# A change to a kernel

A Trainium2 kernel in Tile. Each change is traced through the code before it is run; then its result is given, and at the end why.

## The inputs

From the reference program:

~~~python
D_MODEL = 1024
BATCH = 1
SEQ = 128
DEPTH = 2
DEC_BATCH = 1
DEC_SEQ = 512
PAST_LEN = 128
GRID_W = 64
RET_HEADS = 8
RET_DK = 64
RET_DV = 64
RET_QK = RET_HEADS * RET_DK
RET_WIDTH = RET_HEADS * RET_DV
RET_CHUNK = 128
RET_DECAY_OFFSET = 5.0
MLA_HEADS = 8
MLA_NOPE = 64
MLA_ROPE = 32
MLA_V = 64
MLA_WIDTH = MLA_HEADS * MLA_V
Q_RANK = 256
KV_RANK = 128
D_MIX = RET_WIDTH + MLA_WIDTH
IN_COLS = 2 * RET_QK + 2 * RET_WIDTH + Q_RANK + KV_RANK + MLA_ROPE
D_FF = ((8 * D_MODEL // 3 + 255) // 256) * 256
N_MOD = 6
ROPE_BASE = 10000.0
ATTN_BLOCK = 128
EPS = 1e-6
kernel_name = 'hybrid_retention_mla_diffusion_step'
_drawn_inputs = setup_inputs
def setup_inputs(seed: int = 0) -> dict:
    key = jax.random.key(seed)
    keys = jax.random.split(key, 32)
    def nrm(i, shape, scale):
        return jax.random.normal(keys[i], shape, jnp.float32) * scale
    def gain(i, shape):
        return 1.0 + 0.05 * jax.random.normal(keys[i], shape, jnp.float32)
    decay_base = RET_DECAY_OFFSET + jnp.arange(RET_HEADS, dtype=jnp.float32)
    st_shape = (DEC_BATCH, DEPTH, RET_HEADS, RET_DK, RET_DV)
    return {
        'x_prompt': nrm(0, (BATCH, SEQ, D_MODEL), 1.0),
        'x_sample': nrm(1, (DEC_BATCH, DEC_SEQ, D_MODEL), 1.0),
        'cache_ckv': nrm(2, (DEC_BATCH, DEPTH, PAST_LEN, KV_RANK), 1.0),
        'cache_krope': nrm(3, (DEC_BATCH, DEPTH, PAST_LEN, MLA_ROPE), 1.0),
        'state_ret_fwd': nrm(4, st_shape, 0.5),
        'state_ret_bwd': nrm(5, st_shape, 0.5),
        'c': nrm(6, (DEC_BATCH, D_MODEL), 1.0),
        'c_ctx': nrm(7, (D_MODEL,), 1.0),
        'w_mod': nrm(8, (DEPTH, D_MODEL, N_MOD * D_MODEL), 0.5 * D_MODEL ** -0.5),
        'b_mod': nrm(9, (DEPTH, N_MOD * D_MODEL), 0.02),
        'g_norm_mix': gain(10, (DEPTH, D_MODEL)),
        'g_norm_ffn': gain(11, (DEPTH, D_MODEL)),
        'w_in': nrm(12, (DEPTH, D_MODEL, IN_COLS), D_MODEL ** -0.5),
        'g_q_a': gain(13, (DEPTH, Q_RANK)),
        'w_q_b': nrm(14, (DEPTH, Q_RANK, MLA_HEADS * (MLA_NOPE + MLA_ROPE)), Q_RANK ** -0.5),
        'g_kv_a': gain(15, (DEPTH, KV_RANK)),
        'w_kv_b': nrm(16, (DEPTH, KV_RANK, MLA_HEADS * (MLA_NOPE + MLA_V)), KV_RANK ** -0.5),
        'g_qn': gain(17, (DEPTH, MLA_NOPE)),
        'g_qr': gain(18, (DEPTH, MLA_ROPE)),
        'g_kn': gain(19, (DEPTH, MLA_NOPE)),
        'g_kr': gain(20, (DEPTH, MLA_ROPE)),
        'ret_p_fwd': decay_base + nrm(21, (DEPTH, RET_HEADS), 0.1),
        'ret_p_bwd': decay_base + nrm(22, (DEPTH, RET_HEADS), 0.1),
        'g_ret_gn': gain(23, (DEPTH, RET_WIDTH)),
        'b_ret_gn': nrm(24, (DEPTH, RET_WIDTH), 0.02),
        'w_o': nrm(25, (DEPTH, D_MIX, D_MODEL), D_MIX ** -0.5),
        'w_ffn_in': nrm(26, (DEPTH, D_MODEL, 2 * D_FF), D_MODEL ** -0.5),
        'w_ffn_out': nrm(27, (DEPTH, D_FF, D_MODEL), D_FF ** -0.5),
    }
def setup_inputs(seed=0):
    import zlib
    import numpy as np
    out = dict(_drawn_inputs(seed))
    spreads = {}
    factors = {'cache_ckv': 6.494,
     'cache_krope': 8.0,
     'state_ret_fwd': 3.18,
     'state_ret_bwd': 3.065,
     'g_norm_ffn': 2.885,
     'g_q_a': 8.0,
     'g_qn': 8.0,
     'g_qr': 8.0,
     'g_kn': 8.0,
     'g_ret_gn': 6.182,
     'b_ret_gn': 8.0}
    for name, (base, spread) in spreads.items():
        noise = np.random.default_rng([zlib.crc32(name.encode()), seed]).standard_normal(out[name].shape)
        drawn = base * np.exp(spread * noise) if base else spread * noise
        out[name] = __import__('jax').numpy.asarray(drawn.astype(out[name].dtype))
    for name, factor in factors.items():
        out[name] = (out[name] * factor).astype(out[name].dtype)
    return out
~~~

## The kernel

This version passes the check below. Parts that the changes do not touch are left out, as marked.

~~~python
from contextlib import ExitStack
import concourse.bass as bass
import concourse.tile as tile
from concourse import mybir
from concourse._compat import with_exitstack
F32 = mybir.dt.float32
F32R = mybir.dt.float32r
I32 = mybir.dt.int32
U32 = mybir.dt.uint32
AF = mybir.ActivationFunctionType
ALU = mybir.AluOpType
AX = mybir.AxisListType
P = 128
D = 1024
NL = 2
H = 8
NT = 5
TT = NT * P
KD = D // P
DFF = 2816
NFF = DFF // P
CHUNKS = ((0, 4), (4, 8), (8, 12), (12, 16), (16, 20), (20, 22))
EPS = 1e-6
# ... lines 24 to 29 stand in the diff
AHEAD = 6
FIRST_MOD = (((0, 128, 0),), ((128, 384, 0),), ((384, 512, 0), (512, 640, 1)))
RET = ("iigggiiigg",
       "riiririri",
       "ririririi")
PRO = "aiaiapaiippbibcpppbhbhch"
ATT = ("hcphpspsschpmcspcpmTssTTmnTTscsnn",
       "phhppstsptpstshvptstvTTnvTmsvTsmvnTnm",
       "pspptthhtpptssptvhsmvvvssvTTTnTTsnnmm",
       "thshvhtsststmvwTvtsvsvsTmTmTwT")
C_MIX, C_FFN, C_QA, C_KVA, C_RG, C_RB, C_QN, C_KN = 0, 8, 16, 18, 19, 23, 27, 28
def ffn_out_units(c0, c1):
# ... lines 42 to 50 stand in the diff
    for b in range(i, c1 - c0):
        o += [(1, b), (7, b - 1), (5, b), (3, b - 1), (6, b), (4, b - 1), (2, b)]
    return [(j, c0 + b) for j, b in o]
def stream():
# ... lines 55 to 62 stand in the diff
    for k in range(4):
        u.append(("in_low", k, 832))
    for r in range(4):
        u.append(("in_rg", r, 1024))
    for r in range(4):
        for k in range(4):
            u.append(("in_ret", (r, k), 768))
    for p in range(4):
        u.append(("kvq", p, 640))
    for q in range(4):
        for k in range(2):
            u.append(("w_o", (q, k), 1024))
    for c0, c1 in CHUNKS:
        for f in range(c0, c1):
            for g in range(2):
                u.append(("ffn_in", (f, g), 1024))
        for half in range(2):
            for k in ffn_out_units(c0, c1):
                u.append(("ffn_out", (half, k), 1024))
# ... lines 82 to 89 left out
):
    nc = tc.nc
    V, S, PE, GP = nc.vector, nc.scalar, nc.tensor, nc.gpsimd
# ... lines 93 to 102 left out
    def nm(s):
        cnt[0] += 1
        return f"{s}_{cnt[0]}"
    def big(shape, s, dt=F32):
        t = sl.tile([P, 1280], dt, tag="sl", name=nm(s))
        return view(t, shape)
# ... lines 109 to 127 left out
    def ps1(s):
        return p1.tile([P, 512], F32, tag="b1", name=nm(s))
    def ps2(s):
        return p2.tile([P, 1024], F32, tag="b2", name=nm(s))
# ... lines 132 to 142 left out
    S.activation(out=sc_e, in_=cond_t, func=AF.Exp, scale=-1.0)
    V.tensor_scalar(out=sc_e, in0=sc_e, scalar1=1.0, scalar2=None, op0=ALU.add)
    V.reciprocal(out=sc_e, in_=sc_e)
    V.tensor_tensor(out=sc_e, in0=sc_e, in1=cond_t, op=ALU.mult)
    scv = cp.tile([P, KD, 2, 16], F32, name="scv")
    V.tensor_copy(out=scv, in_=sc_e.unsqueeze(3).broadcast_to([P, KD, 2, 16]))
# ... lines 149 to 154 left out
    gt_d = [[dp.tile([2, D], F32, name=f"gt_d{l}_{i}") for i in range(2)] for l in range(NL)]
    def gemv_steps(l, g, wide=True, ahead=0):
        both = ps2("gemv") if wide else None
        acc = both[:, :512] if wide else ps1("gemv")
        raws = {}
        def load(k):
            for i in range(2):
                if wide:
                    raw = big([P, 1024], "wm")
# ... lines 164 to 167 left out
                raws[k, i] = raw
# ... lines 169 to 172 left out
        for k in range(KD):
            if k + ahead < KD:
                load(k + ahead)
            for j in range(4):
                PE.matmul(acc[32 * j:32 * j + 32, :], lhsT=scv[:, k].rearrange("p a b -> p (a b)"),
                          rhs=raws[k, j // 2][:, 512 * (j % 2):512 * (j % 2) + 512], start=(k == 0), stop=(k == KD - 1),
# ... lines 179 to 185 left out
        V.tensor_tensor(out=rows, in0=acc, in1=bm, op=ALU.add)
        tr = both[:, 512:] if wide else ps1("gemvT")
        for c in range(4):
            PE.transpose(tr[:, c * P:(c + 1) * P], rows[:, c * P:(c + 1) * P], ident)
# ... lines 190 to 200 left out
    def first_half(i, dst):
        both = ps2("gemv")
        acc, tr = both[:64, :512], both[:, 512:768]
        raws = []
        for k in range(KD):
            raw = big([P, 1024], "wm")
            nc.sync.dma_start(out=raw, in_=w_mod[0, k * P:(k + 1) * P, i * 1024:i * 1024 + 1024])
            raws.append(raw)
# ... lines 209 to 213 left out
        for k in range(KD):
            for j in range(2):
                PE.matmul(acc[32 * j:32 * j + 32, :], lhsT=scv[:, k].rearrange("p a b -> p (a b)"),
                          rhs=raws[k][:, 512 * j:512 * j + 512], start=(k == 0), stop=(k == KD - 1),
                          tile_position=(0, 32 * j))
        rows = slot([P, 512], "rows")
        V.tensor_tensor(out=rows[:64], in0=acc, in1=bm[:64], op=ALU.add)
        for c in range(4):
            PE.transpose(tr[:, c * 64:(c + 1) * 64], rows[:64, c * P:(c + 1) * P], ident[:64, :64])
        src = tr.rearrange("p (c j s r) -> p j c s r", c=4, j=2, s=2, r=16)
        V.tensor_copy(out=dst.rearrange("p (j c) s -> p j c s", j=2), in_=src[:, :, :, :, 0])
        yield
    def run(gen):
        for _ in gen:
# ... lines 228 to 230 left out
    for l in range(NL):
        off = 0
        for kind, args, w in weight_units():
            where[l, kind, args] = (off, w)
            off += P * w
        items += [(l, kind, args) for kind, args in stream()]
    state = {"load": 0, "next": 0}
    raws = {}
    sums = {}
    ready = []
    done = set()
# ... lines 242 to 249 stand in the diff
        raws[l, kind, args] = raw
    def load_item(l, kind, args):
# ... lines 252 to 277 stand in the diff
    def prefetch(n):
        while state["next"] < len(items):
            l, kind, args = items[state["next"]]
            if sum(cost(r[0]) for r in ready) + cost(kind) > n:
                break
            while state["load"] < min(len(items), state["next"] + (4 if kind == "prod" else 2)):
                load_item(*items[state["load"]])
                state["load"] += 1
            state["next"] += 1
            if kind == "prod":
                hi, lo = make_product(l, *args)
            else:
                raw = raws.pop((l, kind, args))
                w = where[l, kind, args][1]
                hi, lo = wgt("wh", F32R)[:, :w], wgt("wl", F32R)[:, :w]
                S.copy(out=hi, in_=raw)
                (nc.gpsimd if kind in ("kvq", "w_o") else V).tensor_tensor(out=lo, in0=raw, in1=f(hi), op=ALU.subtract)
            ready.append((kind, args, hi, lo))
    def take(n, kind, args=None):
        while len(ready) < n:
            prefetch(sum(cost(r[0]) for r in ready) + 2)
        got = [ready.pop(0) for _ in range(n)]
        for g in got:
            assert g[0] == kind, (g[0], kind)
            assert args is None or g[1] == args, (g[1], args)
        return [(g[2], g[3]) for g in got]
    def mm3(ps, a, b, first, last, more=False):
        (ah, al), (bh, bl) = a, b
        PE.matmul(ps, lhsT=ah, rhs=bh, start=first, stop=False, skip_group_check=more)
        PE.matmul(ps, lhsT=ah, rhs=bl, start=False, stop=False, skip_group_check=more)
        PE.matmul(ps, lhsT=al, rhs=bh, start=False, stop=last, skip_group_check=more)
    def rsqrt_of(v, w):
        y = small(w, "ry")
        a = small(w, "ra")
        V.tensor_scalar(out=y.bitcast(I32), in0=v.bitcast(I32), scalar1=-0.5, scalar2=1597463007.0,
                        op0=ALU.mult, op1=ALU.add)
        if w == 1:
            V.tensor_scalar(out=v, in0=v, scalar1=-0.5, scalar2=None, op0=ALU.mult)
            for _ in range(3):
# ... lines 317 to 319 left out
        for _ in range(3):
# ... lines 321 to 324 left out
    def rsqrt_act(v, w):
        y = small(w, "ry")
        a = small(w, "ra")
        S.activation(out=y, in_=v, func=AF.Ln)
        S.activation(out=y, in_=y, func=AF.Exp, scale=-0.5)
        V.scalar_tensor_tensor(out=a, in0=y, scalar=-0.5, in1=y, op0=ALU.mult, op1=ALU.mult)
        V.tensor_tensor(out=a, in0=a, in1=v, op=ALU.mult)
        V.scalar_tensor_tensor(out=y, in0=a, scalar=1.5, in1=y, op0=ALU.add, op1=ALU.mult)
# ... lines 333 to 335 left out
    xs_next = [[slot([P, 512], "x") for _ in range(2)] for _ in range(NT)]
    def load_x0():
        for t in ORDER:
            for h in range(2):
                c = slice(h * 512, (h + 1) * 512)
# ... lines 341 to 363 left out
    def log_gammas():
# ... lines 365 to 372 left out
        V.tensor_scalar(out=pc, in0=pr, scalar1=-100.0, scalar2=120.0, op0=ALU.max, op1=ALU.min)
        V.tensor_scalar(out=n_t, in0=pc, scalar1=magic, scalar2=None, op0=ALU.add)
        V.tensor_scalar(out=n_t, in0=n_t, scalar1=magic, scalar2=None, op0=ALU.subtract)
        V.tensor_tensor(out=f_t, in0=n_t, in1=pc, op=ALU.subtract)
        ln2 = 0.6931471805599453
        S.activation(out=w_t, in_=n_t, func=AF.Exp, scale=-ln2)
        V.tensor_scalar(out=w_t, in0=w_t, scalar1=1.0 + 2.0 ** -8, scalar2=None, op0=ALU.mult)
        V.tensor_scalar(out=w_t.bitcast(U32), in0=w_t.bitcast(U32), scalar1=0x7F800000, scalar2=None,
                        op0=ALU.bitwise_and)
# ... lines 382 to 384 left out
        V.tensor_scalar(out=e_t, in0=f_t, scalar1=coef[8], scalar2=None, op0=ALU.mult)
        for i in range(7, 0, -1):
            V.scalar_tensor_tensor(out=e_t, in0=e_t, scalar=coef[i], in1=f_t, op0=ALU.add, op1=ALU.mult)
        V.scalar_tensor_tensor(out=e_t, in0=e_t, scalar=1.0, in1=w_t, op0=ALU.add, op1=ALU.mult)
        om, es, s_t, s2 = tiny("lg_om"), tiny("lg_es"), tiny("lg_s"), tiny("lg_s2")
        V.tensor_scalar(out=om, in0=e_t, scalar1=-1.0, scalar2=1.0, op0=ALU.mult, op1=ALU.add)
        S.activation(out=LG, in_=om, func=AF.Ln)
        V.tensor_scalar(out=es, in0=e_t, scalar1=0.5, scalar2=None, op0=ALU.min)
        V.tensor_scalar(out=s_t, in0=es, scalar1=-1.0, scalar2=2.0, op0=ALU.mult, op1=ALU.add)
        V.reciprocal(out=s_t, in_=s_t)
        V.tensor_tensor(out=s_t, in0=s_t, in1=es, op=ALU.mult)
        V.tensor_tensor(out=s2, in0=s_t, in1=s_t, op=ALU.mult)
        at = tiny("lg_at")
        V.tensor_scalar(out=at, in0=s2, scalar1=1.0 / 17.0, scalar2=None, op0=ALU.mult)
        for i in (15, 13, 11, 9, 7, 5, 3):
            V.scalar_tensor_tensor(out=at, in0=at, scalar=1.0 / i, in1=s2, op0=ALU.add, op1=ALU.mult)
        V.scalar_tensor_tensor(out=at, in0=at, scalar=1.0, in1=s_t, op0=ALU.add, op1=ALU.mult)
        V.tensor_scalar(out=at, in0=at, scalar1=-2.0, scalar2=None, op0=ALU.mult)
        msk = tiny("lg_msk").bitcast(U32)
        V.tensor_scalar(out=msk, in0=e_t, scalar1=0.5, scalar2=None, op0=ALU.is_le)
        V.copy_predicated(out=LG, mask=msk, data=at)
# ... lines 406 to 409 left out
        S.activation(out=G128, in_=LGP, func=AF.Exp, scale=float(P))
    ST = [cp.tile([P, 4, 64], F32, name=f"st{d}") for d in range(2)]
    x_d = dp.tile([TT, D], F32, name="x_d")
    def x_src(l, t, h):
        c = slice(h * 512, (h + 1) * 512)
# ... lines 415 to 417 left out
    def tok(t):
        return slice(t * P, (t + 1) * P)
    def new_T():
        return [[big([P, 2, TT], n, F32R) for _ in range(4)] for n in ("Th", "Tl")]
    def Tk(T, k, c):
        return T[0][k // 2][:, k % 2, c], T[1][k // 2][:, k % 2, c]
    def inv_rms(xs):
        ms = small(2, "ms")
        for h in range(2):
            S.activation(out=junk, in_=xs[h], func=AF.Square, scale=1.0 / 32.0, accum_out=ms[:, h:h + 1])
        v = small(1, "v")
        V.scalar_tensor_tensor(out=v, in0=ms[:, 0:1], scalar=EPS, in1=ms[:, 1:2], op0=ALU.add, op1=ALU.add)
        return rsqrt_of(v, 1)
    def normed(xs, t, xn, r, wide=False):
        both = ps2("nT") if wide else None
        for h in range(2):
            V.tensor_scalar(out=xn[h], in0=xs[h], scalar1=r, scalar2=None, op0=ALU.mult)
            ps = both[:, h * 512:(h + 1) * 512] if wide else ps1("nT")
            for kk in range(4):
                PE.transpose(ps[:, kk * P:(kk + 1) * P], xn[h][:, kk * P:(kk + 1) * P], ident)
            yield h, ps.rearrange("p (a b) -> p a b", a=4)
    def norm_mod(xs, t, G, SH, shc, T, r):
        s = 1 if t == 4 else 0
        for h, ps in normed(xs, t, xs, r):
            tmp = slot([P, 4, P], "htmp")
            for kk in range(4):
# ... lines 444 to 447 left out
                else:
                    S.activation(out=tmp[:, kk], in_=ps[:, kk], func=AF.Identity,
                                 scale=G[:, k, s:s + 1], bias=SH[:, shc + k, s:s + 1])
            for j in range(2):
                th, tl = T[0][2 * h + j][:, :, tok(t)], T[1][2 * h + j][:, :, tok(t)]
                S.copy(out=th, in_=tmp[:, 2 * j:2 * j + 2])
                V.tensor_tensor(out=tl, in0=tmp[:, 2 * j:2 * j + 2], in1=f(th), op=ALU.subtract)
    def norm_quarters(xs, t, G, SH, shc, B):
        s = 1 if t == 4 else 0
        xn = [slot([P, 512], "xn") for _ in range(2)]
        cols = []
        for th in range(2):
            a, b = max(t * P, th * HT), min(t * P + P, th * HT + HT)
            if a < b:
                cols.append((th, slice(a - th * HT, b - th * HT), slice(a - t * P, b - t * P)))
        for h, ps in normed(xs, t, xn, inv_rms(xs), True):
            for kk in range(4):
                k = 4 * h + kk
                for th, dc, sc in cols:
                    if kk < 2:
                        V.tensor_scalar(out=B[h][th][:, kk, dc], in0=ps[:, kk, sc], scalar1=G[:, k, s:s + 1],
                                        scalar2=SH[:, shc + k, s:s + 1], op0=ALU.mult, op1=ALU.add)
                    else:
                        S.activation(out=B[h][th][:, kk, dc], in_=ps[:, kk, sc], func=AF.Identity,
                                     scale=G[:, k, s:s + 1], bias=SH[:, shc + k, s:s + 1])
    def first_norm(xs, X):
        for t in ORDER:
            for h, ps in normed(xs[t], t, xs[t], inv_rms(xs[t])):
                S.copy(out=X[2 * h][:, :, tok(t)], in_=ps[:, 0:2])
                V.tensor_copy(out=X[2 * h + 1][:, :, tok(t)], in_=ps[:, 2:4])
    def first_scale(X, G):
        for j in range(4):
            for kk in range(2):
                k = 2 * j + kk
                for a, b, s in ((0, 512, 0), (512, 640, 1)):
                    x = X[j][:, kk, a:b]
                    if kk == 0:
                        V.tensor_scalar(out=x, in0=x, scalar1=G[:, k, s:s + 1], scalar2=None, op0=ALU.mult)
                    else:
                        S.activation(out=x, in_=x, func=AF.Copy, scale=G[:, k, s:s + 1])
    def first_shift(X, SH, T):
        for g in FIRST_MOD:
            for j in range(4):
                for kk in range(2):
                    k = 2 * j + kk
                    for a, b, s in g:
                        x, sh = X[j][:, kk, a:b], SH[:, k, s:s + 1]
                        hi, lo = T[0][j][:, kk, a:b], T[1][j][:, kk, a:b]
                        S.activation(out=hi, in_=x, func=AF.Identity, bias=sh)
                        V.scalar_tensor_tensor(out=lo, in0=x, scalar=sh, in1=f(hi), op0=ALU.add, op1=ALU.subtract)
    def gain(l, g_col, sc_chunk, name):
        G = lp.tile([P, KD, 2], F32, tag=name, name=nm(name))
        V.scalar_tensor_tensor(out=G, in0=modT[l][:, sc_chunk:sc_chunk + KD, :], scalar=1.0,
                               in1=gc_t[:, l, g_col:g_col + KD].unsqueeze(2).broadcast_to([P, KD, 2]),
                               op0=ALU.add, op1=ALU.mult)
# ... lines 503 to 532 left out
    for l in range(NL):
        mT = modT[l]
        gl = gc_t[:, l]
        if l == 0:
# ... lines 537 to 539 left out
            scale, shift = first_half(1, mT[:, 8:16]), first_half(0, mT[:, 0:8])
# ... lines 541 to 557 left out
        def in_tok_mm(ws, t, w, ps):
            assert (l, "T", t) in done
            n = KD // len(ws)
            for k in range(KD):
                wh, wl = ws[k // n]
# ... lines 563 to 656 left out
        V.scalar_tensor_tensor(out=GQK, in0=gl[:, C_QN:C_QN + 1], scalar=96.0 ** -0.5, in1=gl[:, C_KN:C_KN + 1],
                               op0=ALU.mult, op1=ALU.mult)
# ... lines 659 to 668 left out
        V.tensor_copy(out=cosg[:, 1, :, 1], in_=cosg[:, 1, :, 0])
        ident8 = slot([P, P], "ident8")
        V.tensor_scalar(out=ident8, in0=ident, scalar1=0.125, scalar2=None, op0=ALU.mult)
# ... lines 672 to 691 left out
        V.tensor_scalar(out=KDt, in0=KDt, scalar1=0.125, scalar2=None, op0=ALU.mult)
# ... lines 693 to 696 left out
        S.copy(out=cc_[:, 0], in_=craw)
        V.tensor_tensor(out=cc_[:, 1], in0=craw, in1=f(cc_[:, 0]), op=ALU.subtract)
# ... lines 699 to 702 left out
        V.tensor_reduce(out=sm0, in_=S0, axis=AX.X, op=ALU.add)
        V.tensor_scalar(out=sm0, in0=sm0, scalar1=-1.0 / 64.0, scalar2=None, op0=ALU.mult)
        V.tensor_tensor(out=S0, in0=S0, in1=sm0.unsqueeze(2).broadcast_to([P, 8, 64]), op=ALU.add)
# ... lines 706 to 715 left out
        def in_ret_steps(r):
            ws = take(4, "in_ret")
# ... lines 718 to 766 left out
        def ret_steps(u):
# ... lines 768 to 773 left out
            both = ps2("rT")
# ... lines 775 to 802 left out
            both = ps2("rS")
# ... lines 804 to 814 left out
            if u < 4:
                qd = []
                for d in range(2):
                    q_ = slot([P, 4, P], "qd")
                    GP.tensor_tensor(out=q_, in0=qT.rearrange("p (c n) -> p c n", c=4),
# ... lines 820 to 822 left out
            ov = ps1("ov")
            for i in range(4):
                c = slice(i * P, (i + 1) * P)
                for a in range(2):
                    PE.matmul(ov[64 * a:64 * a + 64, c], lhsT=blk(2, i)[:, 64 * a:64 * a + 64], rhs=sps[a][:, i],
                              start=True, stop=(u == 4), tile_position=(0, 64 * a))
                if u < 4:
                    for d in range(2):
                        for a in range(2):
                            rows = slice(64 * a, 64 * a + 64)
                            PE.matmul(ov[rows, c], lhsT=ST[d][rows, i], rhs=qd[d][rows, i], start=False, stop=(d == 1),
                                      tile_position=(64 * a, 64 * a))
            yield 2.8
            if u < 4:
                cat[u] = big([P, 2, TT], "cat", F32R)
            group_norm(ov, u)
            yield 0.9
        def final_state_steps():
            for d in range(2):
                vd = slot([P, 512], "vdp")
                decayed(vd, PV, d, 0, H)
                U = ps1("UP")[:, :256].rearrange("p (r e) -> p r e", r=4)
                for r in range(4):
                    for a in range(2):
                        c = slice(r * P + 64 * a, r * P + 64 * a + 64)
                        PE.matmul(U[64 * a:64 * a + 64, r], lhsT=PK[:, c], rhs=vd[:, c], start=True, stop=True,
                                  tile_position=(0, 64 * a))
                so = slot([P, 4, 64], "so")
                S.copy(out=so, in_=U)
# ... lines 852 to 856 left out
        def pair_steps(p):
            (wh, wl), = take(1, "kvq")
            KH = big([P, 6, 2, 96], "KH")
# ... lines 860 to 863 left out
            for g in range(3):
                ps = ps1("kvb")
                for j in range(2):
# ... lines 867 to 872 left out
                    mm3(ps[:, 256 * j:256 * j + 256], a, (wh[:, :256], wl[:, :256]), True, True)
                kv = ps.rearrange("p (t a e) -> p t a e", t=2, a=2)
                S.copy(out=KH[:, 2 * g:2 * g + 2, :, 0:64], in_=kv[:, :, :, 0:64])
                S.copy(out=VS[:, 2 * g:2 * g + 2], in_=kv[:, :, :, 64:128])
                S.activation(out=jk[:, 4 * g:4 * g + 4], in_=ps.rearrange("p (a e) -> p a e", a=4)[:, :, 0:64],
                             func=AF.Square, scale=0.125)
                yield 0.7
            v = small(32, "kv")
            V.tensor_reduce(out=v[:, 0:12], in_=jk, axis=AX.X, op=ALU.add)
# ... lines 882 to 887 left out
            for t0, n in ((0, 2), (2, 2), (4, 1)):
                ps = ps1("qb")[:, :192 * n]
                for j in range(n):
                    for k in range(2):
                        c = slice(256 + 192 * k, 448 + 192 * k)
                        mm3(ps[:, 192 * j:192 * j + 192], (qa[k][:, 0, tok(t0 + j)], qa[k][:, 1, tok(t0 + j)]),
                            (wh[:, c], wl[:, c]), k == 0, k == 1)
                S.copy(out=QH[:, t0:t0 + n].rearrange("p a b c -> p (a b c)"), in_=ps)
                S.activation(out=jq[:, 2 * t0:2 * t0 + 2 * n], in_=ps.rearrange("p (a e) -> p a e", e=96),
                             func=AF.Square, scale=0.125)
# ... lines 898 to 900 left out
            V.tensor_reduce(out=v[:, 12:22], in_=jq[:, :, 0:64], axis=AX.X, op=ALU.add)
            V.tensor_reduce(out=v[:, 22:32], in_=jq[:, :, 64:96], axis=AX.X, op=ALU.add)
# ... lines 903 to 921 left out
            if p < 3:
                prefetch(2)
            yield 0.1
        KT, QTh, PKQ = {}, {}, {}
        def head_steps(h):
            p, a = h // 2, h % 2
            KH, QH = KHs[p], QHs[p]
            kq = big([P, 2, TT], "kT", F32R)
            ps = ps1("kT")[:96]
            for i in range(4):
                PE.transpose(ps[:, i * P:(i + 1) * P], KH[:, i, a], ident)
            S.copy(out=kq[:96, 0, :512], in_=ps)
            V.tensor_tensor(out=kq[:96, 1, :512], in0=ps, in1=f(kq[:96, 0, :512]), op=ALU.subtract)
            yield 0.45
            ps = ps1("qT")[:96]
            for i in range(4):
                PE.transpose(ps[:, i * P:(i + 1) * P], QH[:, i, a], ident)
            qh, ql = slot([P, 512], "qh", F32R), slot([P, 512], "ql", F32R)
            S.activation(out=qh[:96], in_=ps, func=AF.Copy, scale=GQK[:96])
            V.scalar_tensor_tensor(out=ql[:96], in0=ps, scalar=GQK[:96], in1=f(qh[:96]),
                                   op0=ALU.mult, op1=ALU.subtract)
            yield 0.45
            ps = ps1("kTc")[:96]
            for i, src in enumerate((KH[:, 4, a], KH[:, 5, a], QH[:, 4, a])):
                PE.transpose(ps[:, i * P:(i + 1) * P], src, ident)
            S.copy(out=kq[:96, 0, 512:], in_=ps[:, 0:P])
            V.tensor_tensor(out=kq[:96, 1, 512:], in0=ps[:, 0:P], in1=f(kq[:96, 0, 512:]), op=ALU.subtract)
            if a == 0:
                PKQ[p] = slot([P, 2, 2, P], "pkq")
            S.copy(out=PKQ[p][:96, a, 0], in_=ps[:, P:2 * P])
            S.activation(out=PKQ[p][:96, a, 1], in_=ps[:, 2 * P:3 * P], func=AF.Copy, scale=GQK[:96])
# ... lines 953 to 955 left out
        def softmax_steps(h):
            kq, (qh, ql) = KT[h], QTh[h]
            Ps[h] = [None] * 2
            for t in range(4):
                ps = ps2("S")
                for n in range(2):
                    ks = slice(n * 320, n * 320 + 320)
                    mm3(ps[:, 192 + 320 * n:512 + 320 * n], (qh[:96, tok(t)], ql[:96, tok(t)]),
# ... lines 964 to 966 left out
                V.tensor_reduce(out=nm_, in_=s, axis=AX.X, op=ALU.max, negate=True)
                if t % 2 == 0:
                    Ps[h][t // 2] = big([P, 2, TT], "P")
# ... lines 970 to 973 left out
                GP.tensor_tensor(out=p, in0=p, in1=sm.broadcast_to([P, TT]), op=ALU.mult)
# ... lines 975 to 979 left out
        def pt_steps(h):
            assert all((l, "P", h, t) in done for t in range(4))
            PTs[h] = []
            for kt in range(5):
                pt = ps1("PT")
                for t in range(4):
                    PE.transpose(pt[:, t * P:(t + 1) * P], Ps[h][t // 2][:, t % 2, kt * P:(kt + 1) * P], ident)
                sb = slot([P, 512], "PTs")
                S.copy(out=sb, in_=pt)
                PTs[h].append(sb)
                yield 0.45
        def pv_steps(p):
            o = ps1("po")
            for kt in range(5):
                for a in range(2):
                    PE.matmul(o[64 * a:64 * a + 64, :], lhsT=value(p, kt, a), rhs=PTs[2 * p + a][kt],
# ... lines 996 to 998 left out
            split(cat[4 + p], slice(0, 512), o)
            yield 0.9
        def prompt_steps(p):
            assert 2 * p + 1 in KT
            cat[4 + p] = big([P, 2, TT], "cat", F32R)
            ps = ps1("Sp")[:, :256]
            for a in range(2):
                PE.matmul(ps[:, a * P:(a + 1) * P], lhsT=PKQ[p][:96, a, 1], rhs=PKQ[p][:96, a, 0], start=True, stop=True)
            nm_ = small(2, "nmax")
            V.tensor_reduce(out=nm_, in_=ps.rearrange("p (h k) -> p h k", h=2), axis=AX.X, op=ALU.max, negate=True)
# ... lines 1009 to 1016 left out
            pt = ps1("PTp")[:, :256]
            for a in range(2):
                PE.transpose(pt[:, a * P:(a + 1) * P], pp[:, a], ident)
            sb = slot([P, 256], "PTps")
            S.copy(out=sb, in_=pt)
            o = ps1("pop")[:, :P]
            for a in range(2):
                PE.matmul(o[64 * a:64 * a + 64, :], lhsT=value(p, 5, a), rhs=sb[:, a * P:(a + 1) * P],
                          start=True, stop=True, tile_position=(0, 64 * a))
            split(cat[4 + p], slice(512, 640), o)
# ... lines 1027 to 1033 left out
        def w_o_steps():
            for n in range(1, 4):
                prefetch(2 * n)
# ... lines 1037 to 1041 left out
                  n=head_steps(2 * p + 2) if p < 3 else none, t=pt_old, T=pt_steps(2 * p), v=pv_old,
                  m=prompt_steps(p), c=tail, w=w_o_steps() if p == 3 else none)
            pt_old, pv_old = pt_steps(2 * p + 1), pv_steps(p)
        run(pt_old)
        run(pv_old)
        xs = [None] * NT
        gtb = {}
        def apply_gate(ps, t, cs):
            s = 1 if t == 4 else 0
            h = cs.start // 512
            c = slice(cs.start - 512 * h, cs.stop - 512 * h)
# ... lines 1053 to 1064 stand in the diff
            xs[t] = []
            for h in range(2):
                x = slot([P, 512], "x")
                nc.sync.dma_start(out=x, in_=x_src(l, t, h))
                xs[t].append(x)
        for q in range(2):
            ws = take(2, "w_o")
            prefetch(LOOK)
            for t in ORDER:
                wo_mm(ws, q, t)
        G2 = gain(l, C_FFN, 32, "G2")
        ws = take(4, "w_o")
        B = [[big([P, 4, HT], "B") for _ in range(2)] for _ in range(2)]
        M = {j: [big([P, 4, HT], n, F32R) for n in ("Mh", "Ml")] for j in (1, 2)}
        def operand(j, src, c, neg=False):
            hi, lo = M[j][0][:, :, c], M[j][1][:, :, c]
            if neg:
                S.activation(out=hi, in_=src, func=AF.Copy, scale=-1.0)
                V.scalar_tensor_tensor(out=lo, in0=src, scalar=-1.0, in1=f(hi), op0=ALU.mult, op1=ALU.subtract)
# ... lines 1084 to 1160 stand in the diff
        seen = {fb: set() for fb in range(NFF)}
# ... lines 1162 to 1175 stand in the diff
            ks = ffn_out_units(c0, c1)
            for half in range(2):
                if half == 0:
                    p = ps1("fo"), ps1("fo"), ps1("fo"), ps2("fo")
                    accs = [p[0], p[1], p[2], p[3][:, :512], p[3][:, 512:]]
                else:
                    p = ps2("fo"), ps1("fo"), ps1("fo"), ps1("fo")
                    accs = [p[0][:, :512], p[0][:, 512:], p[1], p[2], p[3]]
                last = ci == len(CHUNKS) - 1 and half == 1
                for k0 in ks:
                    (wh, wl), = take(1, "ffn_out")
                    prefetch(6)
                    order = [(t, kk) for kk in range(2) for t in range(NT)]
                    if last:
                        order = [(t, kk) for t in range(NT) for kk in range(2)]
                    for n, (t, kk) in enumerate(order):
                        k = k0 + kk
                        mm3(accs[t], (act[k][:, 0, tok(t)], act[k][:, 1, tok(t)]),
                            (wh[:, kk * 512:kk * 512 + 512], wl[:, kk * 512:kk * 512 + 512]), k == c0, k == c1 - 1)
                        if k == c1 - 1:
                            apply_gate(accs[t], t, slice(half * 512, half * 512 + 512))
                            if ci == len(CHUNKS) - 1:
                                c = slice(half * 512, half * 512 + 512)
                                if l < NL - 1:
                                    dst = x_d[tok(t), c]
# ... lines 1201 to 1208 stand in the diff
            if l + 1 < NL and ci == GEMV_CHUNK:
                gemv = gemv_steps(l + 1, 0, wide=False, ahead=1)
                next(gemv)
            for n, _ in enumerate(first if ci == 0 else in_steps(ci)):
                if gemv is not None and n >= 2 and n % 3 == 0:
                    next(gemv, None)
            if gemv is not None:
                run(gemv)
            out_steps(ci)
        xs_next = xs
_OUTS = [((1, 128, 1024), 'float32'), ((1, 512, 1024), 'float32'), ((1, 2, 128, 128), 'float32'),
         ((1, 2, 128, 32), 'float32'), ((1, 2, 8, 64, 64), 'float32'), ((1, 2, 8, 64, 64), 'float32')]
def _layout(inp):
# ... lines 1222 to 1240 left out
    for l in range(NL):
# ... lines 1242 to 1244 left out
        for kind, g, w in weight_units():
            if kind == "in_low":
                u = kmaj(w_in[g * 256:(g + 1) * 256, 2048:2464], 2)
            elif kind == "in_rg":
                u = kmaj(w_in[:, 1536 + g * P:1536 + (g + 1) * P], 8)
            elif kind == "in_ret":
# ... lines 1251 to 1253 left out
            elif kind == "kvq":
                u = np.concatenate([a["w_kv_b"][l][:, g * 256:(g + 1) * 256],
                                    kmaj(a["w_q_b"][l][:, g * 192:(g + 1) * 192], 2)], axis=1)
            elif kind == "w_o":
                q, k = g
                u = kmaj(w_o[k * 512:(k + 1) * 512, q * 256:(q + 1) * 256], 4)
            elif kind == "ffn_in":
                fb, i = g
                u = kmaj(w_fi[:, DFF * i + fb * P:DFF * i + (fb + 1) * P], 8)
            else:
                half, k = g
                u = kmaj(w_fo[k * P:(k + 2) * P, half * 512:(half + 1) * 512], 2)
            assert u.shape == (P, w), (kind, u.shape)
# ... lines 1267 to 1298 left out
def kernel(**inputs):
# ... lines 1300 to 1306 left out
    args = []
    for name, a in arrays.items():
        args.append(nc.dram_tensor(name, a.shape, _mybir.dt.from_np(a.dtype), kind="ExternalInput").ap())
    for i, (shape, dtype) in enumerate(_OUTS):
        dt = _mybir.dt.from_np(_np.dtype(dtype))
        ap = nc.dram_tensor(f"out_{i}_dram", shape, dt, kind="ExternalOutput").ap()
        args.append(ap[0] if i < 2 else ap)
    with _tile.TileContext(nc) as tc:
        tile_hybrid_step(tc, *args)
    r = _run(nc, [arrays], core_ids=[0])
    return tuple(r.results[0][f"out_{i}_dram"] for i in range(len(_OUTS)))
~~~

## The check

Each version is built for the chip and then run in the instruction-level simulator with its race detector on. The run must end, and the outputs must be finite and agree with the reference within bounds. A version can fail by a data race, a semaphore race, a deadlock, NaN or inf, wrong values, a read of memory that it has not written, or a refusal by the build. The simulator fills memory that was never written with NaN and refuses most reads of bytes that still belong to an earlier tile. Tile gives a tile its slot at its first write; tiles of one tag take their slots in the order in which the code first writes them, while other ready work may be reordered; a deadlock over slots is found when the kernel is built. The race detector takes semaphore waits and drains, with what follows from them, as order. Queue order serves between TensorE's matmuls and transposes, except in the row-tile case below; on another engine it does not order a compute instruction's write after an earlier compute instruction's read, whatever the distance. It also counts as data races, when nothing orders them, two engines on one PSUM bank and 32-partition quadrant, reads included; two matmuls from different row tiles of one tiling mode into one bank and quadrant; and two Pool instructions in which different Q7 cores both read or both write the same 16 partitions, the cores being counted from each operand's start partition. A wait on an engine's compute instruction covers its earlier compute instructions. Most reads of SBUF or PSUM bytes last written under another tensor's name are refused, padding included.

## Change 1, to the kernel above

~~~diff
--- before.py
+++ after.py
@@ -24,6 +24,7 @@
 NGC = 29
 LOOK = 4
 HT = TT // 2
+LEAD = 4
 GEMV_CHUNK = 1
 FRONT = ("lgllbglgblgrbgbgrnrbGgngrnfGGgGrrGGrGGrG",
          "gnnnglnflglblbnrlrbGGggGbrrgrGggGGrbrgGr")
@@ -42,9 +43,10 @@
     return list(range(c0, c1, 2))
 def product_order(c0, c1, first):
     if first:
-        o = [(1, 0), (2, 0), (1, 1), (2, 1), (5, 0), (5, 1), (6, 0), (6, 1), (7, 0), (7, 1), (3, 0), (3, 1), (4, 0),
-             (1, 2), (4, 1), (5, 2), (2, 2), (6, 2)]
-        i = 3
+        o = [(j, b) for b in range(4) for j in (1, 2)]
+        o += [(5, 0), (5, 1), (6, 0), (6, 1), (7, 0), (7, 1), (3, 0), (3, 1), (4, 0), (5, 2), (4, 1), (5, 3), (6, 2),
+              (6, 3), (7, 2), (7, 3), (3, 2), (4, 2)]
+        i = c1
     else:
         o = [(1, 0), (5, 0), (2, 0), (6, 0), (1, 1), (5, 1), (7, 0), (3, 0), (6, 1), (4, 0), (2, 1)]
         i = 2
@@ -55,8 +57,11 @@
     out = [(kind, args) for kind, args, _ in weight_units() if not kind.startswith("ffn")]
     for ci, (c0, c1) in enumerate(CHUNKS):
         fo = [("ffn_out", (half, k)) for half in range(2) for k in ffn_out_units(c0, c1)]
-        out += [("prod", p) for p in product_order(c0, c1, ci == 0) + [(3, c1 - 1), (7, c1 - 1)]]
-        out += fo[:1] + [("prod", (4, c1 - 1))] + fo[1:]
+        out += [("prod", p) for p in product_order(c0, c1, ci == 0)]
+        if ci == 0:
+            out += [("prod", (j, c1 - 1)) for j in (3, 4)] + fo
+        else:
+            out += [("prod", (j, c1 - 1)) for j in (3, 7)] + fo[:1] + [("prod", (4, c1 - 1))] + fo[1:]
     return out
 def weight_units():
     u = []
@@ -242,8 +247,6 @@
     def cost(kind):
         return 1 if kind == "prod" else 2
     def load_piece(l, kind, args):
-        if (l, kind, args) in raws:
-            return
         off, w = where[l, kind, args]
         raw = wgt("raw")[:, :w]
         nc.sync.dma_start(out=raw, in_=wts[l, off:off + P * w].rearrange("(p f) -> p f", p=P))
@@ -252,26 +255,33 @@
         if kind != "prod":
             load_piece(l, kind, args)
         elif args[0] == 1:
+            for u in range(1 if args[1] < LEAD else 2):
+                load_piece(l, "ffn_in", (args[1], u))
+        elif args[0] == 5 and args[1] < LEAD:
             for u in range(2):
                 load_piece(l, "ffn_in", (args[1], u))
     def make_product(l, j, fb):
-        u0, u1 = raws[l, "ffn_in", (fb, 0)], raws[l, "ffn_in", (fb, 1)]
-        a11, a12, a21, a22 = u0[:, :512], u0[:, 512:], u1[:, :512], u1[:, 512:]
+        u0, u1 = raws[l, "ffn_in", (fb, 0)], raws.get((l, "ffn_in", (fb, 1)))
+        a11, a12 = u0[:, :512], u0[:, 512:]
+        a21, a22 = (None, None) if u1 is None else (u1[:, :512], u1[:, 512:])
+        E = GP if fb < LEAD else V
         if j == 5:
             sums[fb, 1] = slot([P, 512], "S1")
-            V.tensor_tensor(out=sums[fb, 1], in0=a21, in1=a22, op=ALU.add)
+            E.tensor_tensor(out=sums[fb, 1], in0=a21, in1=a22, op=ALU.add)
         elif j == 6:
             sums[fb, 2] = slot([P, 512], "S2")
-            V.tensor_tensor(out=sums[fb, 2], in0=sums[fb, 1], in1=a11, op=ALU.add)
+            E.tensor_tensor(out=sums[fb, 2], in0=sums[fb, 1], in1=a11, op=ALU.add)
         elif j == 7:
-            V.tensor_tensor(out=a21, in0=a21, in1=a11, op=ALU.add)
+            E.tensor_tensor(out=a21, in0=a21, in1=a11, op=ALU.add)
         elif j == 3:
-            V.tensor_tensor(out=a12, in0=a12, in1=sums[fb, 2], op=ALU.add)
+            E.tensor_tensor(out=a12, in0=a12, in1=sums[fb, 2], op=ALU.add)
         src = {1: a11, 2: a12, 3: a12, 4: a22, 5: sums.get((fb, 1)), 6: sums.get((fb, 2)), 7: a21}[j]
         t = wgt("wprod", F32R)
         hi, lo = t[:, :512], t[:, 512:]
         S.copy(out=hi, in_=src)
         V.tensor_tensor(out=lo, in0=src, in1=f(hi), op=ALU.subtract)
+        if j == 2 and fb < LEAD:
+            del raws[l, "ffn_in", (fb, 0)]
         if j == 4:
             del raws[l, "ffn_in", (fb, 0)], raws[l, "ffn_in", (fb, 1)]
         return hi, lo
@@ -1053,12 +1063,14 @@
             tmp = slot([P, 512], "yt")[:, :cs.stop - cs.start]
             V.tensor_tensor(out=tmp, in0=ps, in1=gtb["g"][2 * s + h][:, c], op=ALU.mult)
             V.tensor_tensor(out=xs[t][h][:, c], in0=xs[t][h][:, c], in1=tmp, op=ALU.add)
-        def wo_mm(ws, q, t):
-            ps = ps1("wo")[:, :256]
+        def wo_acc(ps, ws, t):
             for k in range(KD):
                 wh, wl = ws[k // 4]
                 c = slice((k % 4) * 256, (k % 4 + 1) * 256)
                 mm3(ps, (cat[k][:, 0, tok(t)], cat[k][:, 1, tok(t)]), (wh[:, c], wl[:, c]), k == 0, k == KD - 1)
+        def wo_mm(ws, q, t):
+            ps = ps1("wo")[:, :256]
+            wo_acc(ps, ws, t)
             apply_gate(ps, t, slice(q * 256, (q + 1) * 256))
         gtb["g"] = load_gt(l, 0)
         for t in range(NT):
@@ -1084,77 +1096,96 @@
             else:
                 S.copy(out=hi, in_=src)
                 V.tensor_tensor(out=lo, in0=src, in1=f(hi), op=ALU.subtract)
-        def late_operands():
-            for j in (5, 6, 7, 3, 4):
+        def combine(j, c):
+            if j not in M:
                 M[j] = [big([P, 4, HT], n, F32R) for n in ("Mh", "Ml")]
-            for j in (5, 6, 7, 3, 4):
-                for c in (slice(0, 192), slice(192, HT)):
-                    (b11, b12), (b21, b22) = [[B[i][n][:, :, c] for n in range(2)] for i in range(2)]
-                    if j == 5:
-                        V.tensor_tensor(out=b11, in0=b12, in1=b11, op=ALU.subtract)
-                    elif j == 6:
-                        V.tensor_tensor(out=b11, in0=b22, in1=b11, op=ALU.subtract)
-                    elif j == 7:
-                        V.tensor_tensor(out=b12, in0=b12, in1=b22, op=ALU.subtract)
-                    elif j == 4:
-                        V.tensor_tensor(out=b21, in0=b21, in1=b11, op=ALU.subtract)
-                    operand(j, {5: b11, 6: b11, 7: b12, 3: b22, 4: b21}[j], c, j == 3)
+            (b11, b12), (b21, b22) = [[B[i][n][:, :, c] for n in range(2)] for i in range(2)]
+            if j == 5:
+                V.tensor_tensor(out=b11, in0=b12, in1=b11, op=ALU.subtract)
+            elif j == 6:
+                V.tensor_tensor(out=b11, in0=b22, in1=b11, op=ALU.subtract)
+            elif j == 7:
+                V.tensor_tensor(out=b12, in0=b12, in1=b22, op=ALU.subtract)
+            elif j == 4:
+                V.tensor_tensor(out=b21, in0=b21, in1=b11, op=ALU.subtract)
+            operand(j, {5: b11, 6: b11, 7: b12, 3: b22, 4: b21}[j], c, j == 3)
+        EARLY, LATE = slice(0, 192), slice(192, HT)
+        def wo_part(t, q):
+            ps = ps1("wo")[:, :256]
+            wo_acc(ps, ws[2 * (q - 2):2 * (q - 2) + 2], t)
+            return ps
         for i, t in enumerate(ORDER):
-            for q in range(2):
-                wo_mm(ws[2 * q:2 * q + 2], 2 + q, t)
+            pss = [wo_part(t, q) for q in (2, 3)]
             if i > 0:
                 norm_quarters(xs[ORDER[i - 1]], ORDER[i - 1], G2, mT, 24, B)
             if i == 3:
                 operand(1, B[0][0], slice(0, HT), True)
-                operand(2, B[1][0], slice(0, HT))
+                operand(2, B[1][0], slice(0, HT), True)
+            for q in (2, 3):
+                apply_gate(pss[q - 2], t, slice(q * 256, (q + 1) * 256))
             if i == 2:
                 prefetch(LOOK)
         blocks = {}
-        def product(j, fb, act, lead):
+        def product(j, fb, act):
             (wh, wl), = take(1, "prod", (j, fb))
-            prefetch(6)
+            lead = fb < LEAD
+            if not (lead and j < 3):
+                prefetch(6)
             if fb not in blocks:
-                if lead:
-                    blocks[fb] = [ps1("A")[:, :HT], None, None, big([P, 1280], "fe")]
-                else:
+                blocks[fb] = {"e": big([P, 1280], "fe")}
+                if not lead:
                     ab = ps2("AB")
-                    blocks[fb] = [ab[:, :HT], ab[:, 512:512 + HT], None, big([P, 1280], "fe")]
+                    blocks[fb].update(A=ab[:, :HT], B=ab[:, 512:512 + HT])
             bl = blocks[fb]
-            if j == 2 and lead:
-                bl[1] = ps1("B")[:, :HT]
+            if lead and j == 1:
+                bl["X"] = ps1("X")[:, :HT]
             if j == 5:
                 if not lead:
-                    bl[2] = ps1("D")[:, :HT]
-                elif fb == 0:
-                    both = ps2("D")
-                    bl[2] = both[:, :HT]
-                    blocks[1][2] = both[:, 512:512 + HT]
-            A, Bk, Dk, e = bl
-            ps = {2: Bk, 5: Dk, 3: Dk}.get(j, A)
-            for k in range(4):
-                kc = slice(k * P, (k + 1) * P)
-                mm3(ps, (wh[:, kc], wl[:, kc]), (M[j][0][:, k], M[j][1][:, k]), k == 0 and j in (1, 2, 5), k == 3,
-                    j not in (1, 2, 5))
-            e1, e2, u = e[:, :HT], e[:, HT:TT], e[:, TT:TT + HT]
+                    bl["D"] = ps1("D")[:, :HT]
+                elif fb < 2:
+                    ab = ps2("AD")
+                    bl.update(A=ab[:, :HT], D=ab[:, 512:512 + HT])
+                else:
+                    bl.update(A=ps1("A")[:, :HT], D=ps1("D")[:, :HT])
+            e = bl["e"]
+            bank = {5: "D", 3: "D", 1: "A", 2: "B"}.get(j, "A")
+            if lead and j < 3:
+                bank = "X"
+            ps = bl[bank]
+            new = bank not in seen[fb]
+            seen[fb].update((bank, j))
+            for n in range(3):
+                for k in range(4):
+                    kc = slice(k * P, (k + 1) * P)
+                    PE.matmul(ps, lhsT=(wl if n == 1 else wh)[:, kc], rhs=M[j][n == 2][:, k], start=new and n + k == 0,
+                              stop=n == 2 and k == 3, skip_group_check=not new)
+            e1, e2, u, s1 = e[:, :HT], e[:, HT:TT], e[:, TT:TT + HT], e[:, TT + HT:]
             if j == 1:
-                S.copy(out=e1, in_=A)
+                S.copy(out=s1 if lead else e1, in_=ps)
             elif j == 2:
-                V.tensor_tensor(out=e1, in0=e1, in1=Bk, op=ALU.subtract)
-            elif j == 5:
-                S.copy(out=u, in_=Dk)
-            elif j == 6:
-                S.copy(out=e2, in_=A)
+                if lead:
+                    S.activation(out=e1, in_=ps, func=AF.Silu, scale=-1.0)
+                else:
+                    V.tensor_tensor(out=e1, in0=e1, in1=ps, op=ALU.add)
+            elif j in (5, 6):
+                d = u if j == 5 else e2
+                if lead:
+                    V.tensor_tensor(out=d, in0=s1, in1=ps, op=ALU.add)
+                else:
+                    S.copy(out=d, in_=ps)
             elif j == 7:
-                V.tensor_tensor(out=u, in0=u, in1=A, op=ALU.add)
+                V.tensor_tensor(out=u, in0=u, in1=ps, op=ALU.add)
             elif j == 3:
-                V.tensor_tensor(out=e2, in0=e2, in1=Dk, op=ALU.add)
-                S.activation(out=e[:, :TT], in_=e[:, :TT], func=AF.Silu, scale=-1.0)
-            seen[fb].add(j)
+                V.tensor_tensor(out=e2, in0=e2, in1=ps, op=ALU.add)
+                c = slice(HT if lead else 0, TT)
+                S.activation(out=e[:, c], in_=e[:, c], func=AF.Silu, scale=-1.0)
             if j in (3, 7) and {3, 7} <= seen[fb]:
                 assert {1, 2, 5, 6} <= seen[fb]
                 V.tensor_tensor(out=e2, in0=e2, in1=u, op=ALU.mult)
             if j == 4:
-                V.tensor_tensor(out=e1, in0=e1, in1=A, op=ALU.mult)
+                if lead:
+                    V.tensor_tensor(out=s1, in0=s1, in1=ps, op=ALU.add)
+                V.tensor_tensor(out=e1, in0=e1, in1=s1 if lead else ps, op=ALU.mult)
                 act[fb] = big([P, 2, TT], "act", F32R)
                 split(act[fb], slice(0, TT), e[:, :TT])
                 del blocks[fb]
@@ -1162,14 +1193,26 @@
         acts = [{} for _ in CHUNKS]
         def in_steps(ci):
             c0, c1 = CHUNKS[ci]
-            for j, fb in product_order(c0, c1, ci == 0) + [(3, c1 - 1), (7, c1 - 1)]:
-                product(j, fb, acts[ci], fb < 2)
+            for j, fb in product_order(c0, c1, ci == 0) + [(3, c1 - 1), (4 if ci == 0 else 7, c1 - 1)]:
+                product(j, fb, acts[ci])
                 yield
         first = in_steps(0)
-        for _ in range(4):
+        combine(5, EARLY)
+        prefetch(LOOK)
+        for _ in range(5):
             next(first)
+            prefetch(4)
         norm_quarters(xs[ORDER[-1]], ORDER[-1], G2, mT, 24, B)
-        late_operands()
+        combine(5, LATE)
+        for _ in range(3):
+            next(first)
+            prefetch(5)
+        prefetch(6)
+        for j in (6, 7, 3, 4):
+            for c in (EARLY, LATE):
+                combine(j, c)
+            next(first)
+            next(first)
         def out_steps(ci):
             c0, c1 = CHUNKS[ci]
             act = acts[ci]
@@ -1201,8 +1244,8 @@
                                 else:
                                     dst = y_prompt[:, c] if t == 4 else y_sample[tok(t), c]
                                 nc.sync.dma_start(out=dst, in_=xs[t][half])
-                        if half == 0 and k0 == c0 and n == (2 if c1 - c0 == 2 else 1):
-                            product(4, c1 - 1, act, False)
+                        if ci > 0 and half == 0 and k0 == c0 and n == (2 if c1 - c0 == 2 else 1):
+                            product(4, c1 - 1, act)
         gtb["g"] = load_gt(l, 1)
         for ci in range(len(CHUNKS)):
             gemv = None
~~~

### Trace

1. Hunks in order.
- `LEAD = 4`: marks blocks 0 to 3.
- `product_order`: new list for chunk 0, `i = c1`.
- `stream`: chunk 0 ends in (3,3), (4,3), then `fo`.
- `load_piece`: the early return is removed.
- `load_item`, `make_product`: lead blocks load unit 0 at j=1, units 0 and 1 at j=5; sums move to `GP`; unit 0 is deleted at j=2.
- `wo_acc`: split out of `wo_mm`.
- `combine`, `wo_part`, `product`: `M[j]` made lazily on tag "sl"; two "b1" tiles held across `norm_quarters`; `M[2]` negated; banks X, A, B, D; new region `s1` of "fe".
- `in_steps` and the start of chunk 0: new interleave of `combine`, `prefetch`, `next(first)`.
- `out_steps`: `product(4, ...)` only for `ci > 0`.

2. Do stream and consumer agree? With `i = c1 = 4`, `range(4, 4)` is empty. The list has 8 + 18 = 26 items; (3,3) and (4,3) make 28 = 4 × 7, each (j, b) once. `in_steps(0)` appends `(3, c1 - 1), (4 ...)`, as `stream` does. For `ci > 0` both append (3), (7), and (4) comes after the first `ffn_out` unit in both. The assert `{1, 2, 5, 6} <= seen[fb]` holds: (6,b) precedes (7,b) and (3,b) for b = 0..3.

3. Does `raws` always hold the key? Loads run up to `state["next"] + 4` for a product. `del` of (b,0) at (2,b) must come before the reload at (5,b), or the reload is deleted.
- (2,0) is item 1, (5,0) item 8; load of item 8 happens at next = 5. Safe.
- (2,1) item 3, (5,1) item 9, loaded at next = 6.
- (2,2) item 5, (5,2) item 17; (2,3) item 7, (5,3) item 19.
At j=1 and j=2 `u1` is None and `src` picks `a11`, `a12` only. At j=5 both fresh raws exist. j=4 deletes both, both present. For fb ≥ 4, j=1 loads both once, so the removed guard is not needed.

4. Weights in place: j=7 writes `a21 += a11` after j=5 read `a21`; j=3 writes `a12` of the reloaded unit; j=2 read the first copy. Order per block is 5, 6, 7, 3, 4 in all four. `GP.tensor_tensor` takes raws and `slot` tiles, all SBUF, fp32, from partition 0 over 128 partitions. The Trainium skill, GPSIMD Engine Reference, warns that consecutive Pool instructions are no barrier across cores; here core k reads the partitions core k wrote, and `sums[fb, 1]` is a tracked tile between j=5 and j=6.

5. Algebra, with Pj = Aj·Mj. M1 = −b11, M2 = −b21 (now negated), M5 = b12−b11, M6 = b22−b12+b11, M7 = b12−b22, M3 = −b22, M4 = b21−M6.
- Non-lead: e1 = P1, then `e1 + ps` = P1 + P2 = −(a11 b11 + a12 b21). Before: P1 − a12 b21. Same. A accumulates P1, P6, P7, P4; D holds P5, P3.
- Lead: X takes P1, `s1` = P1; j=2 has `new` false, X = P1+P2, `e1` = Silu(−X). j=5: D = P5, u = P1+P5. j=6: A is new, e2 = P1+P6. j=7: A = P6+P7, u = P1+P5+P6+P7. Non-lead: u = P5, plus A = P1+P6+P7. Equal. j=3: e2 = P1+P6+P5+P3 in both; Silu on `slice(HT, TT)` only. j=4: s1 = P1+P6+P7+P4, equal to non-lead A.
The loop over n gives wh·Mh, wl·Mh, wh·Ml (`M[j][n == 2]`), the three terms of `mm3`. `s1` is columns 960:1280, width 320, inside [P, 1280], written at j=1 before any read.

6. Start flags. `seen[fb]` mixes bank names and integers, no clash. `start` is set only on the first matmul into a bank. Each accumulator owns a bank: `ab[:, :320]` and `ab[:, 512:832]` lie in the two banks of a "b2" tile. The Trainium skill, PSUM — Partial Sum Buffer, says the hardware allows a synchronised read mid-group; here the copy of X between j=1 and j=2 comes after the j=1 product's `stop`.

7. Is `seen` fresh and is `ws` still the right list? `seen` is built per layer before `first`. `wo_part` reads `ws = take(4, "w_o")`, slices 0:2 and 2:4 for q = 2, 3, as before.

8. `combine(5, EARLY)` runs before the last `norm_quarters`. It reads `B[0][1]` columns 0:192, tokens 320:512 (tiles 2, 3), and `B[0][0]` columns 0:192 (tiles 0, 1). The definition of `ORDER` is left out. `B[.][0]` is fully read at i = 3 in the passing code, so tiles 0, 1, 2 are ORDER[0..2] in some order; the last two are 3 and 4. LATE, tokens 512:640, is tile 4. If tile 4 is last, EARLY is fully written at i = 4; the split at 192 fits that, though the line is unseen. The last norm then writes only `B[h][1][:, :, 192:320]`, disjoint from the in-place `b11`. `M[1]` was taken from `b11` at i = 3, before the overwrite.

9. Operand readiness. Nexts 1 to 8 use M1, M2. Then combine 6, products (5,0), (5,1); combine 7, (6,0), (6,1); combine 3, (7,0), (7,1); combine 4, (3,0), (3,1). Each M[j] is complete, both halves, before its first product. In-place order 5, 6, 7, 3, 4 per column half is kept.

10. `apply_gate` for tile t now follows the norm of tile ORDER[i−1]; they touch different `xs`. Tile t is gated before its norm at i+1. `norm_quarters` uses `ps2("nT")`, so two held "b1" tiles do not block it.

11. PSUM slots. Pool sizes are left out; `out_steps` holds three "b1" and one "b2", and chunk 0 holds two "AD" tiles at once. Two "b2" tiles are 4 banks, leaving at most 4 "b1". X tiles end at j=2. Block 0's AD is last read at (4,0). Block 2 takes D at (5,2), A at (6,2); block 3 D at (5,3), A at (6,3): four "b1" live together, released at (3,2), (4,2), (3,3), (4,3). That needs four slots. The non-lead order in the old code needs D on "b1" only, so it does not fix the count; 8 banks = 2×2 + 4 fits exactly.

12. SBUF slots on "sl". Four "fe" tiles now live from items 0, 2, 4, 6, while B (4), M1, M2, M5 (6) and `cat` wind down; `cat` ends at the last `wo_part`. Peak near combine 4: B remnants, 14 M tiles, 4 fe: up to 21. Later chunks hold 14 M, up to two fe, and `act` tiles. After (4,0) B is gone and each `act` replaces an fe. The "sl" count is left out, so the total cannot be formed. On the raws: blocks 0 and 1 hold four raws from item 9 to item 16, and (5,2) is loaded at next = 14, six live; (5,3) at next = 16 adds two, when block 0's unit 0 is finished at (3,0). The old order also held blocks 0, 1, 2 together. The `wgt` count is unseen.

13. Weighing. Order, keys, algebra, flags and operand legality close. Left are slot counts on "b1", "sl" and `wgt`, which would show as a deadlock at build, and no printed line proves one. The riskiest new read is `combine(5, EARLY)` on `B[0][1]`, closed by the i = 4 call of `norm_quarters(xs[ORDER[i - 1]], ...)` given tile 4 last. A pass is expected, with a slot deadlock the next most likely result.

Verdict before the run: it passes the check (chance of passing: 66 in 100).

### Result

The version passed the check.

## Why change 1 passed

A near version read memory that it had not written, or went out of bounds:

~~~text
RuntimeError: Attempt to read data for sbuf tensor B_819_4443 (id: 624) accessed memory that's potentially conflicting with
  - P_606_3454 (line 112, id: 484)
~~~

From that version to this one:

~~~diff
--- before.py
+++ after.py
@@ -1117,9 +1117,9 @@
         for i, t in enumerate(ORDER):
             pss = [wo_part(t, q) for q in (2, 3)]
+            if i > 0:
+                norm_quarters(xs[ORDER[i - 1]], ORDER[i - 1], G2, mT, 24, B)
             if i == 3:
                 operand(1, B[0][0], slice(0, HT), True)
                 operand(2, B[1][0], slice(0, HT), True)
-            if i > 0:
-                norm_quarters(xs[ORDER[i - 1]], ORDER[i - 1], G2, mT, 24, B)
             for q in (2, 3):
                 apply_gate(pss[q - 2], t, slice(q * 256, (q + 1) * 256))
~~~

The fragile place is the first read of the four `B` tiles in the `ORDER` loop. `norm_quarters` writes them one token tile at a time, and runs one trip behind: trip `i` normalises `ORDER[i - 1]`. `operand(1, B[0][0], slice(0, HT), True)` and `operand(2, B[1][0], ...)` read all 320 columns, tokens 0:320, which come from tiles 0, 1 and half of tile 2. Three norms are needed, and the third is the call at `i == 3`. The change rebuilt this loop body, holding `pss` and moving `apply_gate` to the end, but kept `norm_quarters(xs[ORDER[i - 1]], ...)` above `if i == 3:`.

The near version swaps those two blocks. At `i == 3` only `ORDER[0]` and `ORDER[1]` are normalised, so the columns of `ORDER[2]` are unwritten under the name `B`. The message shows this: `B_819_4443` is read over bytes still belonging to `P_606_3454`, an attention tile from the same "sl" pool. The reader is likely the first `operand` call; the message does not name it. The rule is the check's: most reads of bytes last written under another tensor's name are refused, and this one was. Tile orders a read only after writes that precede it in the code.

`combine(5, EARLY)` is protected by code order too: it follows the `i == 4` norm. Chip: not run.

The trace in hindsight. Step 8 decided it: `B[.][0]` needs three norms before the `i == 3` read, and EARLY needs the `i == 4` norm. It assumed tile 4 is last in the unprinted `ORDER`; the pass confirms it.

Step 12 is false twice. "up to 21": 14 M tiles, 4 fe and the `B` tiles still read by `combine(4, ...)`, `b21` and `b11`, give 20. "four raws from item 9 to item 16": (3,0), (3,1), (4,0), (5,2), (5,3) are items 14, 15, 16, 17, 19, so the first units of blocks 0 and 1 are last read at items 14 and 15, and the second units at (4,0) and (4,1), items 16 and 18. The four are loaded at next = 5 and 6 and are live together only until item 14.

Steps 11 and 12 rested on unprinted pool sizes. The build found no deadlock, which settles the doubts on "b1", "sl" and `wgt`.

To carry over. When a loop that fills a tile piecewise, one trip behind, has its body reordered, list for each read of that tile which columns have been written above it in code order, under that tile's name.
